# A change to a kernel

A Trainium2 kernel in Tile. Each change is traced through the code before it is run; then its result is given, and at the end why.

## The inputs

From the reference program:

~~~python
D_MODEL = 2048
BATCH = 1
SEQ = 512
DEPTH = 1
DEC_BATCH = 8
DEC_SEQ = 8
PAST_LEN = 512
PAGE_SIZE = 128
RET_HEADS = 4
RET_DK = 256
RET_DV = 256
RET_WIDTH = RET_HEADS * RET_DV
RET_CHUNK = 128
NSA_HEADS = 16
NSA_KV = 4
NSA_REP = NSA_HEADS // NSA_KV
HEAD_DIM = 64
NSA_WIDTH = NSA_HEADS * HEAD_DIM
CMP_LEN = 32
CMP_STRIDE = 16
CMP_HIDDEN = 256
SEL_BLK = 64
SEL_TOPK = 16
WINDOW = 512
WIN_QBLK = 128
SEL_QBLK = 32
SCALE = HEAD_DIM ** -0.5
D_MIX = RET_WIDTH + NSA_WIDTH
SPLITS = (RET_HEADS * RET_DK, RET_HEADS * RET_DK, RET_WIDTH, RET_WIDTH, NSA_WIDTH, 6 * NSA_KV * HEAD_DIM, 3 * NSA_HEADS)
D_IN = sum(SPLITS)
D_FF = 5632
CONV_W = 3
EPS = 1e-6
kernel_name = 'retnet_nsa_hymba_convffn_step'
_drawn_inputs = setup_inputs
def setup_inputs(seed: int = 0) -> dict:
    key = jax.random.key(seed)
    ks = iter(jax.random.split(key, 32))
    def nrm(shape, scale):
        return jax.random.normal(next(ks), shape, jnp.float32) * scale
    n_pages = PAST_LEN // PAGE_SIZE
    n_used = DEC_BATCH * n_pages
    n_pool = n_used + max(1, n_used // 4)
    win_buf = min(WINDOW, PAST_LEN)
    L = DEPTH
    return {
        'x_prompt': nrm((BATCH, SEQ, D_MODEL), 1.0),
        'x_sample': nrm((DEC_BATCH, DEC_SEQ, D_MODEL), 1.0),
        'cache_kv': nrm((L, n_pool, PAGE_SIZE, 4, NSA_KV, HEAD_DIM), 1.0),
        'cache_win': nrm((L, DEC_BATCH, win_buf, 2, NSA_KV, HEAD_DIM), 1.0),
        'state_ret': nrm((L, DEC_BATCH, RET_HEADS, RET_DK, RET_DV), 0.5),
        'state_conv': nrm((L, DEC_BATCH, CONV_W - 1, 2 * D_FF), 1.0),
        'page_table': jax.random.permutation(next(ks), n_pool)[:n_used].reshape(DEC_BATCH, n_pages).astype(jnp.int32),
        'g_attn': 1.0 + nrm((L, D_MODEL), 0.1),
        'w_in': nrm((L, D_MODEL, D_IN), D_MODEL ** -0.5),
        'q_norm': 1.0 + nrm((L, HEAD_DIM), 0.1),
        'k_norm_cmp': 1.0 + nrm((L, HEAD_DIM), 0.1),
        'k_norm_slc': 1.0 + nrm((L, HEAD_DIM), 0.1),
        'k_norm_win': 1.0 + nrm((L, HEAD_DIM), 0.1),
        'cmp_pe': nrm((L, 2, CMP_LEN, HEAD_DIM), 0.5),
        'cmp_w1': nrm((L, 2, CMP_LEN, HEAD_DIM, CMP_HIDDEN), (CMP_LEN * HEAD_DIM) ** -0.5),
        'cmp_b1': nrm((L, 2, CMP_HIDDEN), 0.01),
        'cmp_w2': nrm((L, 2, CMP_HIDDEN, HEAD_DIM), CMP_HIDDEN ** -0.5),
        'cmp_b2': nrm((L, 2, HEAD_DIM), 0.01),
        'ret_gn': 1.0 + nrm((L, RET_HEADS, RET_DV), 0.1),
        'w_out': nrm((L, D_MIX, D_MODEL), D_MIX ** -0.5),
        'g_ffn': 1.0 + nrm((L, D_MODEL), 0.1),
        'w_up': nrm((L, D_MODEL, 2 * D_FF), D_MODEL ** -0.5),
        'conv_w': nrm((L, CONV_W, 2 * D_FF), CONV_W ** -0.5),
        'conv_b': nrm((L, 2 * D_FF), 0.01),
        'w_down': nrm((L, D_FF, D_MODEL), D_FF ** -0.5),
    }
def setup_inputs(seed=0):
    import zlib
    import numpy as np
    out = dict(_drawn_inputs(seed))
    spreads = {}
    factors = {'q_norm': 3.494, 'k_norm_cmp': 8.0, 'cmp_b1': 8.0, 'cmp_b2': 8.0, 'conv_b': 8.0}
    for name, (base, spread) in spreads.items():
        noise = np.random.default_rng([zlib.crc32(name.encode()), seed]).standard_normal(out[name].shape)
        drawn = base * np.exp(spread * noise) if base else spread * noise
        out[name] = __import__('jax').numpy.asarray(drawn.astype(out[name].dtype))
    for name, factor in factors.items():
        out[name] = (out[name] * factor).astype(out[name].dtype)
    return out
~~~

## The kernel

This version passes the check below. Parts that the changes do not touch are left out, as marked.

~~~python
from collections import deque
from contextlib import ExitStack
import numpy as np
import concourse.bass as bass
from concourse import mybir
from concourse.bass import ds
F32 = mybir.dt.float32
F32R = mybir.dt.float32r
I32 = mybir.dt.int32
AF = mybir.ActivationFunctionType
ALU = mybir.AluOpType
AX = mybir.AxisListType
PSUM = bass.MemoryType.PSUM
DRAM = bass.MemoryType.DRAM
NT = 576
NP = 512
HB = 288
D_FF = 5632
EPS = 1e-6
FW = 594
WAIT, NOW = object(), object()
# ... lines 22 to 25 left out
class Stream:
    def __init__(self, k, raw_bufs, ahead):
        self.k = k
        self.raws = {}
        self.raw_order = []
        self.raw_tiles = {}
        self.chunks = []
        self.loaded = 0
        self.prepped = self.split = 0
        self.late = None
        self.used = 0
        self.raw_bufs = raw_bufs
        self.ahead = ahead
        self.parts = {}
        self.last_use = {}
    def add(self, key, ap, shape, sub):
        if key not in self.raws:
            self.raws[key] = (ap, shape)
            self.raw_order.append(key)
# ... lines 45 to 51 stand in the diff
        self.k.nc.sync.dma_start(out=t, in_=ap)
        self.raw_tiles[key] = t
# ... lines 54 to 61 stand in the diff
        lo = self.k.wpool.tile([128, 4, w], F32R, name="wlo", tag="wlo", bufs=self.ahead)
        self.k.nc.scalar.activation(hi, src, AF.Copy)
        self._lo()
        self.late = (hi, lo, src)
        self.parts[self.prepped] = (hi, lo)
        self.prepped += 1
    def _lo(self):
        if self.late:
            hi, lo, src = self.late
            self.k.nc.vector.tensor_tensor(lo, src, hi.bitcast(F32), ALU.subtract)
            self.late = None
# ... lines 73 to 82 stand in the diff
        if j >= self.split:
            self._lo()
        return self.parts.pop(j)
    def prep_to(self, n):
        while self.prepped < min(len(self.chunks), n):
            self._prep()
class Clock:
    def __init__(self):
        self.at = {"pe": 0.0, "dve": 0.0, "act": 0.0, "pool": 0.0, "sync": 0.0}
        self.written, self.read = {}, {}
        self.last = 0.0
    def issue(self, eng, outs, ins, cost, dma=0.0):
# ... lines 95 to 101 left out
        self.at[eng] = t + cost
# ... lines 103 to 111 left out
class Engine:
    def __init__(self, eng, clock, name, cost):
        self._eng, self._clock, self._name, self._cost = eng, clock, name, cost
    def __getattr__(self, f):
# ... lines 116 to 119 left out
        def call(*a, **kw):
            dma = f == "dma_start"
            c = 0.0 if dma else self._cost(f, a, kw)
            outs = [kw["out"] if "out" in kw else a[0]] + [kw[n] for n in ("accum_out",) if n in kw]
# ... lines 124 to 164 left out
        self.gen, self.time, self.last, self.eng, self.done = gen, time, last, "pe", False
class Kern:
# ... lines 167 to 171 left out
        self.threads = []
        self.flags = set()
        self.free = {}
        self.slots = {}
        self.held = set()
    def spawn(self, gen, now=False, first=False):
        k = self.clock
        th = Thread(gen, k.last + 180, k.last)
        self.threads.insert(0, th) if first else self.threads.append(th)
        if now:
            self.step(th)
        return th
    def join(self, *ths):
        while not all(t.done for t in ths):
            yield WAIT
    def step(self, th):
        k = self.clock
        while True:
# ... lines 190 to 214 left out
            else:
                t = k.ready(d) if d != 0 else th.last
# ... lines 217 to 222 left out
    def pump(self):
        k = self.clock.at
        for _ in range(6):
            if max(k["dve"], k["act"]) - k["pe"] > self.backlog:
                return
            for th in list(self.threads):
                if self.runs(th) and self.step(th):
                    break
# ... lines 231 to 244 stand in the diff
            return True
        return False
    def give(self, what):
        self.free[what] += 1
    def act(self, out, in_, func=AF.Copy, **kw):
        return self.nc.scalar.activation(out, in_, func, **kw)
    def sub(self, out, a, b):
        return self.nc.vector.tensor_tensor(out, a, b, ALU.subtract)
    def split(self, hi, lo, src):
        self.act(hi, src)
        self.sub(lo, src, hi.bitcast(F32))
    def split_ps(self, hi, lo, src, p):
        self.held.add(p.tensor.name)
        return self.spawn(self._split(hi, lo, src, p), first=True)
    def split_sb(self, hi, lo, src):
        return self.spawn(self._split(hi, lo, src), first=True)
    def _split(self, hi, lo, src, p=None):
# ... lines 262 to 273 left out
    def tr(self, out, in_):
        k = in_.shape[0]
        self.nc.tensor.transpose(out, in_, self.ident[:k, :k])
    def z(self, name="z"):
        return self.zpool.tile([128, NT], F32, name=name, tag="z")
    def ps(self, tag, shape=(128, 512)):
        t = self.psum.tile(list(shape), F32, name=tag, tag=tag, bufs=PSB[tag])
        self.slots.setdefault(tag, deque(maxlen=PSB[tag])).append(t.tensor.name)
        return t
# ... lines 283 to 289 left out
    def want(self, tag, shape=(128, 512), hold=False):
        yield tag
        while self.slot_free(tag) + 180 > self.clock.at["pe"]:
            yield tag
        t = self.ps(tag, shape)
        if hold:
            self.held.add(t.tensor.name)
        return t
    def done(self, t):
        self.held.discard(t.tensor.name)
    def zp(self):
        free = self.slot_free("zp")
        t = self.ps("zp", (128, 1024))
        self.clock.read[t.tensor.name] = free
        return t
    @staticmethod
    def halves(ps):
        return ps.rearrange("p (a b) -> p a b", a=2)[:, :, :HB]
    @staticmethod
    def h2(t):
# ... lines 310 to 324 stand in the diff
                    last = q == nq - 1 and i == 3
                    for n, (w, x) in enumerate(((hi, ahi), (lo, ahi), (hi, alo))):
                        for h in range(2):
                            self.mm(o[:M, 512 * h:512 * h + HB], w[:, i, :M], x[:, HB * h:HB * h + HB],
                                    first and n == 0, last and n == 2)
                        if n < 2:
                            self.pump()
# ... lines 332 to 338 stand in the diff
        ids = []
        for h in range(len(kts) // 8):
# ... lines 341 to 347 stand in the diff
        for h in range(len(kts) // 8):
            r = kts[8 * h] * 128
            for s in range(2):
                for n, c in enumerate((c0, c1)):
# ... lines 352 to 373 stand in the diff
        nc.vector.memset(self.half, 0.0)
        for h in range(2):
# ... lines 376 to 437 stand in the diff
        if scale is None:
            self.nc.vector.tensor_tensor(self.h2(z[:M]), self.halves(ps)[:M], r, ALU.mult)
        else:
            self.nc.vector.scalar_tensor_tensor(self.h2(z[:M]), self.halves(ps)[:M], scale, r,
                                                op0=ALU.mult, op1=ALU.mult)
        return z
    def gates_done(self, ps):
        nc = self.nc
# ... lines 446 to 448 left out
        self.gsc = self.dram("gsc", (48, 64))
        nc.gpsimd.dma_start(out=self.gsc, in_=z[:48, NP:NT])
        self.gt = self.ppool.tile([128, 4, 48], F32, name="gt")
        yield "pe", z
        p = yield from self.want("fa", hold=True)
# ... lines 454 to 458 left out
    def norms(self, sq, w, sel, n):
# ... lines 460 to 487 left out
        outs = []
# ... lines 489 to 515 left out
    def kv_done(self, kind, gp, ps):
# ... lines 517 to 570 left out
    def add_post(self, gen):
        self.spawn(gen, now=True, first=True)
    def compress(self):
        nc, a = self.nc, self.a
        kv = a["cache_kv"][0].rearrange("n (p t) k g d -> n p t k (g d)", t=2)
        with ExitStack() as es:
# ... lines 577 to 600 left out
            for c in range(2):
# ... lines 602 to 604 left out
                for q in range(5):
                    if q < 4:
                        raws.append(pool.tile([128, 4, 256], F32, name="w1r", tag="pc", bufs=2))
# ... lines 608 to 613 left out
                for ch in range(3):
# ... lines 615 to 622 left out
                    ths = []
                    for s in range(3):
# ... lines 625 to 631 left out
                        for gp in range(2):
# ... lines 633 to 641 left out
                            else:
                                xr = self.z("xr")
# ... lines 644 to 715 left out
    def put_mix(self, kt, c0, src, w):
        hi, lo = self.zr("mh"), self.zr("ml")
# ... lines 718 to 756 left out
    def att_group(self, pool, st, g, dc, blk):
# ... lines 758 to 760 left out
        def load(kind, n):
            ld = pool.tile([128, 512], F32, name="ld", tag="ld", bufs=2)
            if kind == "v":
                nc.sync.dma_start(out=ld[:, :256].rearrange("p (a b) -> p a b", a=4),
                                  in_=self.vs[n, gp].rearrange("p (a b) -> p a b", a=4)[:, :, hs])
            elif kind == "q":
                for s in range(2):
                    nc.sync.dma_start(out=ld[64 * s:64 * s + 64],
                                      in_=self.qs[2 * g + n // 2][64 * (n % 2):64 * (n % 2) + 64])
            else:
                for s in range(2):
                    nc.sync.dma_start(out=ld[64 * s:64 * s + 64], in_=self.ks[n, gp][hs])
            return ld
# ... lines 774 to 891 left out
        ths = []
# ... lines 893 to 906 left out
        self.spawn(self.att_values(pool, st, g, r, half, spans, P, m, ths), first=True)
# ... lines 908 to 922 left out
        self.act(m, m, scale=-1.0)
# ... lines 924 to 969 left out
            st["mix"] = pool.tile([128, 512], F32, name="mx", tag="mx", bufs=2)
# ... lines 971 to 989 left out
            pool = es.enter_context(self.tc.tile_pool(name="dec", bufs=1, side="right"))
            st = {}
            bias = pool.tile([128, 552 + 520], F32, name="bias")
# ... lines 993 to 1088 left out
        self.spawn(self.dec_values(pool, st, b, P, m, late, mr, gd, md), first=True)
    def dec_bias(self, P, p, bias, m, br, hf, w):
# ... lines 1091 to 1093 left out
        add = lambda c0, c1, col: self.nc.vector.tensor_tensor_reduce(
# ... lines 1095 to 1100 left out
    def dec_values(self, pool, st, b, P, m, late, mr, gd, md):
# ... lines 1102 to 1126 left out
        ths = [self.split_ps(pm[0], pm[1], p[:48, :128], p)]
# ... lines 1128 to 1130 left out
        for br in range(2):
# ... lines 1132 to 1135 left out
            c0 = (0, 560)[br]
# ... lines 1137 to 1169 left out
    def ret_done(self, kind, h, half, ps):
        nc = self.nc
        z = self.ev(ps, scale=0.0625 if kind == "k" else None)
        key = (kind, h)
        if half == 0:
            self.rd[key] = self.dram(f"r{kind}{h}", (128, 2 * NT))
        d = self.rd[key]
        if kind in "qk":
            if half == 0:
                self.rx1 = z
                return
            x1 = self.rx1
            yield 0
            t1, t2 = self.z("t1"), self.z("t2")
            tt = nc.vector.tensor_tensor
            tt(t1, x1, self.cos, ALU.mult)
            tt(t2, z, self.sin, ALU.mult)
            tt(t1, t1, t2, ALU.subtract)
            gt = nc.gpsimd.tensor_tensor
            gt(x1, x1, self.sin, ALU.mult)
            gt(z, z, self.cos, ALU.mult)
            gt(z, z, x1, ALU.add)
            nc.gpsimd.dma_start(out=d[:, :NT], in_=t1)
            nc.gpsimd.dma_start(out=d[:, NT:], in_=z)
        else:
            if kind == "g":
                self.act(z, z, AF.Silu)
            nc.gpsimd.dma_start(out=d[:, NT * half:NT * half + NT], in_=z)
        if half == 1:
            self.flags.add(f"r{kind}{h}")
        yield 0
# ... lines 1201 to 1222 left out
    def ret_head(self, pool, h, zeta, bm, xi, dmk, qx):
# ... lines 1224 to 1242 left out
        ths = [self.split_sb(k[0], k[1], kf)]
# ... lines 1244 to 1252 left out
        sm, ths = [], []
        yield "pe", q[1], k[1]
        for j in range(4):
# ... lines 1256 to 1260 left out
            sm.append([pool.tile([128, n], F32R, name=f"s{i}", tag=f"s{i}{j}") for i in range(2)])
# ... lines 1262 to 1312 left out
        of = pool.tile([128, 2, NT], F32, name="of", tag="ld", bufs=3)
# ... lines 1314 to 1362 left out
    def ret_gate(self, pool, h, of):
        while f"rg{h}" not in self.flags:
            yield WAIT
        rg = pool.tile([128, 2, NT], F32, name="rg", tag="ld", bufs=3)
# ... lines 1367 to 1390 left out
    def ret_samples(self, pool, h, S, load_state, kd, sd, vd, bm, qx, of, ths):
# ... lines 1392 to 1422 left out
        ss = pool.tile([64, 1], F32, name="ss", tag="ss")
# ... lines 1424 to 1426 left out
        self.act(ss, ss, AF.Sqrt, scale=1.0 / 256, bias=self.eps[:64])
        yield "dve", ss
        nc.vector.reciprocal(ss, ss)
        nc.vector.tensor_scalar(t, t, ss, None, op0=ALU.mult)
        yield "pe", t
        p = yield from self.want("fa", hold=True)
        for e in range(2):
            self.tr(p[:, 64 * e:64 * e + 64], t[:, 128 * e:128 * e + 128])
        yield "act", p
        self.act(of[:, :, NP:NT], p[:, :128].rearrange("p (e i) -> p e i", e=2))
        self.done(p)
        self.give("samples")
    def ret_state(self, h, b, S, p, load_state):
        sn = self.z("sn")[:, :512]
        yield "dve", p
        self.nc.vector.scalar_tensor_tensor(sn, S[b].rearrange("p a b -> p (a b)"), GAM[h] ** 8, p,
                                            op0=ALU.mult, op1=ALU.add)
        self.done(p)
        self.nc.gpsimd.dma_start(out=self.a["ret_sample"][0, b, h].rearrange("(k p) e -> p k e", p=128),
# ... lines 1446 to 1457 stand in the diff
        nc.vector.tensor_tensor(self.h2(h), self.halves(ps), self.h2(x), ALU.add)
        sq = self.z("sq")
        self.act(sq, h, AF.Square)
        if ot == 0:
# ... lines 1462 to 1470 stand in the diff
        self.acts[kt] = (hi, lo)
    def second_norm(self):
        r = yield from self.norms([self.ssq], NT, self.ones, 2048)
        self.nc.vector.tensor_copy(self.rstd[:, :NP], r[0])
        self.nc.vector.tensor_copy(self.rstd[:, NP:NT], r[1][:, 64:128])
        self.done(r[0])
        self.done(r[1])
    def ffn_consts(self):
        nc, a = self.nc, self.a
        pool = self.fpool
        self.cw = pool.tile([128, 4, 88], F32, name="cw")
# ... lines 1482 to 1491 left out
        src = a["state_conv"][0].rearrange("b r (f p) -> f (b r) p", p=128)
# ... lines 1493 to 1501 left out
        self.U = [[pool.tile([128, FW], F32, name=f"u{i}{s}") for s in range(2)] for i in range(2)]
        for i in range(2):
            for s in range(2):
                nc.gpsimd.memset(self.U[i][s][:, 0:2], 0.0)
        yield 0
    def conv(self, f, s, ps):
        nc = self.nc
        c = 44 * s + f
        U = self.U[f % 2][s]
        r = self.rstd
        tt = nc.vector.tensor_tensor
        d = U[:, NP + 2:FW].rearrange("p (b i) -> p b i", i=10)
        tt(U[:, 2:2 + HB], ps[:, :HB], r[:, :HB], ALU.mult)
        tt(U[:, 2 + HB:2 + NP], ps[:, 512:512 + NP - HB], r[:, HB:NP], ALU.mult)
        tt(d[:, :, 2:10], ps[:, 512 + NP - HB:512 + HB].rearrange("p (b t) -> p b t", b=8),
           r[:, NP:NT].rearrange("p (b t) -> p b t", b=8), ALU.mult)
        nc.gpsimd.tensor_copy(d[:, :, 0:2], self.prev[:, c].rearrange("p (b r) -> p b r", b=8))
        if f % 7 == 0:
# ... lines 1520 to 1555 stand in the diff
        nc.vector.tensor_tensor(h, self.halves(ps), h, ALU.add)
        if last:
            self.spawn(self.store_y(ot))
    def store_y(self, ot):
        nc, a = self.nc, self.a
        h = self.hT[:, ot]
        yt = self.fpool.tile([128, 4, 128], F32, name="yt", tag="yt", bufs=2)
        yd = self.fpool.tile([64, 128], F32, name="yd", tag="yd", bufs=2)
        p = yield from self.want("fa")
        for t in range(4):
            self.tr(p[:, 128 * t:128 * t + 128], h[:, 128 * t:128 * t + 128])
        self.act(yt, p.rearrange("p (a b) -> p a b", a=4))
        yield 0
        p = yield from self.want("f2")
        self.tr(p[:64, :128], h[:, NP:NT])
# ... lines 1571 to 1575 left out
    def run(self):
        tc, nc, a = self.tc, self.nc, self.a
        with ExitStack() as es:
# ... lines 1579 to 1586 left out
            self.acts = [None] * 16
            self.st = Stream(self, 2, 4)
            w_in, w_out, w_up, w_down = a["w_in"][0], a["w_out"][0], a["w_up"][0], a["w_down"][0]
            K16 = list(range(16))
            plan = []
            for kind in ("k_cmp", "v_cmp"):
                for gp in range(2):
                    plan.append(("kv", kind, gp, 5120 + 256 * KIND[kind] + 128 * gp))
            plan.append(("gates", None, None, 6656))
            for gp in range(2):
                for kind in ("k_slc", "k_win", "v_slc", "v_win"):
                    plan.append(("kv", kind, gp, 5120 + 256 * KIND[kind] + 128 * gp))
                for i in range(4):
                    plan.append(("q", 4 * gp + i, None, 4096 + 512 * gp + 128 * i))
            for h in range(4):
                for kind, c0 in (("q", 0), ("k", 1024), ("v", 2048)):
# ... lines 1603 to 1632 stand in the diff
            self.kdec = pp.tile([128, 2, 2, 64], F32, name="kdec")
            self.kcd = [pp.tile([128, 2, 8, 32], F32R, name=f"kcd{i}") for i in range(2)]
            self.kcp = pp.tile([128, 4, 32], F32, name="kcp")
            self.vcp = pp.tile([128, 4, 64], F32, name="vcp")
# ... lines 1637 to 1648 stand in the diff
                    self.add_post(self.gates_done(ps))
                elif p[0] == "q":
# ... lines 1651 to 1714 stand in the diff
        for ot in range(16):
            acts = [self.gs[4 * c + i] for i in range(4)]
            ps, = self.gemm([([downs[c][ot]], 128, [0, 1, 2, 3], acts)])
            self.down_done(ot, ps, c == 10)
        for i in range(4):
            self.gs.pop(4 * c + i)
    def add_down(self, w, c):
        ids = []
        for o2 in range(8):
            ap = w[512 * c:512 * c + 512, 256 * o2:256 * o2 + 256].rearrange("(k p) c -> p k c", p=128)
            for s in range(2):
                ids.append(self.st.add(("down", c, o2), ap, (4, 256), lambda t, s=s: t[:, :, 128 * s:128 * s + 128]))
        return ids
def constants():
    f = np.float32
    c = {"c_ident": np.eye(128, dtype=f)}
# ... lines 1731 to 1759 left out
    same = (i[:, None] // 8 == i[None] // 8) & (i[None] >= i[:, None])
# ... lines 1761 to 1781 left out
    for name, shape in _OUTS:
# ... lines 1783 to 1787 left out
~~~

## The check

Each version is built for the chip and then run in the instruction-level simulator with its race detector on. The run must end, and the outputs must be finite and agree with the reference within bounds. A version can fail by a data race, a semaphore race, a deadlock, NaN or inf, wrong values, a read of memory that it has not written, or a refusal by the build. The simulator fills memory that was never written with NaN and refuses most reads of bytes that still belong to an earlier tile. Tile gives a tile its slot at its first write; tiles of one tag take their slots in the order in which the code first writes them, while other ready work may be reordered; a deadlock over slots is found when the kernel is built.

## Change 1, to the kernel above

~~~diff
--- before.py
+++ after.py
@@ -45,7 +45,7 @@
         self.chunks.append((key, sub))
         self.last_use[key] = len(self.chunks) - 1
         return len(self.chunks) - 1
-    def _load(self):
+    def load(self):
         key = self.raw_order[self.loaded]
         ap, shape = self.raws[key]
         t = self.k.wpool.tile([128] + list(shape), F32, name="raw", tag="raw", bufs=self.raw_bufs)
@@ -54,8 +54,10 @@
         self.loaded += 1
     def _prep(self):
         key, sub = self.chunks[self.prepped]
+        if key not in self.raw_tiles:
+            self._lo()
         while key not in self.raw_tiles:
-            self._load()
+            self.load()
         src = sub(self.raw_tiles[key])
         w = src.shape[-1]
         hi = self.k.wpool.tile([128, 4, w], F32R, name="whi", tag="whi", bufs=self.ahead)
@@ -73,10 +75,7 @@
             self.split += 1
         done = sum(1 for q in self.raw_order[:self.loaded] if self.last_use[q] < self.split)
         while self.loaded < len(self.raw_order) and self.loaded - done < self.raw_bufs:
-            self._load()
-    def start(self):
-        while self.loaded < min(self.raw_bufs, len(self.raw_order)):
-            self._load()
+            self.load()
     def get(self, j):
         if j >= self.prepped:
             self.prep_to(j + 1)
@@ -231,14 +230,16 @@
             else:
                 return
     backlog = 5000.0
-    def drain(self):
+    def until(self, ok):
         idle = 0
-        while self.threads:
+        while not ok():
             th = min(self.threads, key=lambda t: t.time)
             self.clock.at["pe"] = max(self.clock.at["pe"], th.time)
             idle = 0 if self.step(th) else idle + 1
             if idle > 2000 * (len(self.threads) + 1):
                 raise RuntimeError("threads wait for what never comes")
+    def drain(self):
+        self.until(lambda: not self.threads)
     def take(self, what):
         if self.free[what] > 0:
             self.free[what] -= 1
@@ -310,15 +311,16 @@
         return t.rearrange("p (a b) -> p a b", a=2)
     def dram(self, name, shape):
         return self.dpool.tile(list(shape), F32, name=name)
-    def gemm(self, tiles, on_kt=None):
+    def gemm(self, tiles, on_kt=None, before=None, ahead=None):
         outs = [self.zp() for _ in tiles]
         nq = len(tiles[0][0])
         for q in range(nq):
             parts = [self.st.get(t[0][q]) for t in tiles]
             for i in range(4):
+                if before:
+                    before(tiles[0][2][4 * q + i])
                 for t, o, (hi, lo) in zip(tiles, outs, parts):
-                    kts = t[2]
-                    kt = kts[4 * q + i]
+                    kt = t[2][4 * q + i]
                     ahi, alo = self.acts[kt] if t[3] is None else t[3][kt]
                     M = t[1]
                     first = q == 0 and i == 0
@@ -332,7 +334,7 @@
                 if on_kt:
                     on_kt(tiles[0][2][4 * q + i])
                 if i == 3:
-                    self.st.prep_to(max(t[0][q] for t in tiles) + 1 + self.st.ahead)
+                    self.st.prep_to(max(t[0][q] for t in tiles) + 1 + (ahead or self.st.ahead))
                 self.pump()
         return outs
     def add_tile(self, w, kts, c0, M, key):
@@ -341,7 +343,7 @@
             r = kts[8 * h] * 128
             ap = w[r:r + 1024, c0:c0 + M].rearrange("(k p) c -> p k c", p=128)
             for s in range(2):
-                ids.append(self.st.add((key, c0, h), ap, (8, M), lambda t, s=s: t[:, 4 * s:4 * s + 4, :]))
+                ids.append(self.st.add((key, c0, r), ap, (8, M), lambda t, s=s: t[:, 4 * s:4 * s + 4, :]))
         return ids
     def add_pair(self, w, kts, c0, c1, key):
         ids = ([], [])
@@ -352,22 +354,26 @@
                     ap = w[r:r + 1024, c:c + 128].rearrange("(k p) c -> p k c", p=128)
                     ids[n].append(self.st.add((key, c, h), ap, (8, 128), lambda t, s=s: t[:, 4 * s:4 * s + 4, :]))
         return ids
-    def consts(self):
+    def consts(self, xp):
         nc, a, cp = self.nc, self.a, self.cpool
         self.ident = cp.tile([128, 128], F32, name="ident")
-        nc.scalar.dma_start(out=self.ident, in_=a["c_ident"])
-        rows = self.z("rows")[:82, :128]
+        nc.sync.dma_start(out=self.ident, in_=a["c_ident"])
         v = lambda n, p: a[n].rearrange("l (r c) -> (l r) c", c=p)
-        nc.scalar.dma_start(out=rows[0:16], in_=v("g_attn", 128))
-        nc.scalar.dma_start(out=rows[16:32], in_=v("g_ffn", 128))
-        nc.scalar.dma_start(out=rows[32:40], in_=a["ret_gn"].rearrange("l h (r c) -> (l h r) c", c=128))
-        nc.scalar.dma_start(out=rows[40:44], in_=a["cmp_b1"].rearrange("l c (r p) -> (l c r) p", p=128))
+        ga = xp.tile([16, 128], F32, name="ga")
+        nc.scalar.dma_start(out=ga, in_=v("g_attn", 128))
+        rows = self.rows = xp.tile([66, 128], F32, name="rows")
+        load = nc.gpsimd.dma_start
+        load(out=rows[0:16], in_=v("g_ffn", 128))
+        load(out=rows[16:24], in_=a["ret_gn"].rearrange("l h (r c) -> (l h r) c", c=128))
+        load(out=rows[24:28], in_=a["cmp_b1"].rearrange("l c (r p) -> (l c r) p", p=128))
         for i, n in enumerate(("q_norm", "k_norm_slc", "k_norm_win", "k_norm_cmp")):
             for s in range(2):
-                nc.scalar.dma_start(out=rows[44 + i:45 + i, 64 * s:64 * s + 64], in_=a[n])
+                load(out=rows[28 + i:29 + i, 64 * s:64 * s + 64], in_=a[n])
         for s in range(2):
-            nc.scalar.dma_start(out=rows[48:50, 64 * s:64 * s + 64], in_=a["cmp_b2"].rearrange("l c d -> (l c) d"))
-        nc.scalar.dma_start(out=rows[50:82], in_=a["cmp_pe"].rearrange("l c (k t) d -> (l c k) (t d)", t=2))
+            load(out=rows[32:34, 64 * s:64 * s + 64], in_=a["cmp_b2"].rearrange("l c d -> (l c) d"))
+        load(out=rows[34:66], in_=a["cmp_pe"].rearrange("l c (k t) d -> (l c k) (t d)", t=2))
+        self.page = cp.tile([1, 32], I32, name="page")
+        load(out=self.page, in_=a["page_table"].rearrange("b p -> (b p)").rearrange("(o n) -> o n", o=1))
         self.eps = cp.tile([128, 1], F32, name="eps")
         nc.vector.memset(self.eps, EPS)
         self.half = cp.tile([128, 2], F32, name="half")
@@ -376,62 +382,81 @@
             nc.vector.memset(self.half[64 * h:64 * h + 64, h:h + 1], 1.0)
         self.ones = cp.tile([128, 1], F32, name="ones")
         nc.vector.memset(self.ones, 1.0)
-        self.page = cp.tile([1, 32], I32, name="page")
-        nc.scalar.dma_start(out=self.page, in_=a["page_table"].rearrange("b p -> (b p)").rearrange("(o n) -> o n", o=1))
         self.vec = cp.tile([128, 82], F32, name="vec")
         p = self.ps("f2")
-        self.tr(p[:, :82], rows)
-        nc.vector.tensor_copy(self.vec, p[:, :82])
-        self.qg8 = cp.tile([128, 1], F32, name="qg8")
-        nc.vector.tensor_scalar(self.qg8, self.vec[:, 44:45], 0.125, None, op0=ALU.mult)
+        self.tr(p[:, :16], ga)
+        self.act(self.vec[:, :16], p[:, :16])
+    def more_consts(self):
+        p = self.ps("f2")
+        self.tr(p[:, :66], self.rows)
+        self.act(self.vec[:, 16:82], p[:, :66])
+        self.qg8 = self.cpool.tile([128, 1], F32, name="qg8")
+        self.nc.vector.tensor_scalar(self.qg8, self.vec[:, 44:45], 0.125, None, op0=ALU.mult)
     def root(self, out, in_, n):
         self.act(out, in_, AF.Sqrt, scale=1.0 / n, bias=self.eps[:in_.shape[0]])
         self.nc.vector.reciprocal(out, out)
-    def load_x(self):
+    def x_start(self, xp):
         nc, a = self.nc, self.a
-        self.rstd = self.cpool.tile([128, NT], F32, name="rstd")
-        with self.tc.tile_pool(name="xp", bufs=1, side="right") as xp:
-            xs = []
-            for t in range(5):
-                n = 128 if t < 4 else 64
-                x = xp.tile([128, 2048], F32, name=f"x{t}")
-                src = a["x_prompt"][0, 128 * t:128 * t + 128] if t < 4 else a["x_sample"].rearrange("b t d -> (b t) d")
-                nc.sync.dma_start(out=x[:n], in_=src)
-                xs.append(x)
-            self.st.start()
-            ss = xp.tile([128, 5], F32, name="ss")
-            junk = xp.tile([128, 2048], F32, name="junk")
-            for t in range(5):
-                n = 128 if t < 4 else 64
-                nc.vector.scalar_tensor_tensor(junk[:n], xs[t][:n], 1.0, xs[t][:n], op0=ALU.mult, op1=ALU.mult,
-                                               accum_out=ss[:n, t:t + 1])
-            self.xT = []
-            for kt in range(16):
-                p = self.zp()
-                for t in range(5):
-                    n = 128 if t < 4 else 64
-                    self.tr(p[:, 128 * t:128 * t + n], xs[t][:n, 128 * kt:128 * kt + 128])
-                hi = self.apool.tile([128, NT], F32R, name=f"ah{kt}", tag=f"ah{kt}")
-                lo = self.apool.tile([128, NT], F32R, name=f"al{kt}", tag=f"al{kt}")
-                g = self.vec[:, kt:kt + 1]
-                self.act(hi, p[:, :NT], scale=g)
-                nc.vector.scalar_tensor_tensor(lo, p[:, :NT], g, hi.bitcast(F32), op0=ALU.mult, op1=ALU.subtract)
-                self.acts[kt] = (hi, lo)
-                xt = self.z("xt")
-                if kt % 2:
-                    self.act(xt, p[:, :NT])
-                else:
-                    nc.vector.tensor_copy(xt, p[:, :NT])
-                d = self.dram(f"xT{kt}", (128, NT))
-                nc.gpsimd.dma_start(out=d, in_=xt)
-                self.xT.append(d)
-            self.root(ss[:, 0:4], ss[:, 0:4], 2048)
-            self.root(ss[:64, 4:5], ss[:64, 4:5], 2048)
-            p = self.zp()
-            for t in range(5):
-                n = 128 if t < 4 else 64
-                self.tr(p[:, 128 * t:128 * t + n], ss[:n, t:t + 1].to_broadcast([n, 128]))
-            nc.vector.tensor_copy(self.rstd, p[:, :NT])
+        self.xs, self.xT = [], []
+        for b in range(4):
+            c = slice(512 * b, 512 * b + 512)
+            x = xp.tile([128, 4, 512], F32, name=f"x{b}")
+            d = xp.tile([64, 512], F32, name=f"d{b}")
+            nc.sync.dma_start(out=x, in_=a["x_prompt"][0, :, c].rearrange("(t p) c -> p t c", p=128))
+            nc.sync.dma_start(out=d, in_=a["x_sample"].rearrange("b t d -> (b t) d")[:, c])
+            self.xs.append((x, d))
+            if b < 2:
+                self.st.load()
+        self.ss = xp.tile([128, 4, 4], F32, name="ss")
+        self.ssd = xp.tile([64, 4], F32, name="ssd")
+        self.junk = [xp.tile([128, 512], F32, name=f"junk{i}") for i in range(2)]
+    def x_tile(self, kt):
+        nc = self.nc
+        b, i = kt // 4, kt % 4
+        x, d = self.xs[b]
+        p = self.ps("fa")
+        for t in range(4):
+            self.tr(p[:, 128 * t:128 * t + 128], x[:, t, 128 * i:128 * i + 128])
+        if i == 0:
+            self.px = self.ps("f2")
+            for n in range(4):
+                self.tr(self.px[:, 64 * n:64 * n + 64], d[:, 128 * n:128 * n + 128])
+        pd = self.px[:, 64 * i:64 * i + 64]
+        hi = self.apool.tile([128, NT], F32R, name=f"ah{kt}", tag=f"ah{kt}")
+        lo = self.apool.tile([128, NT], F32R, name=f"al{kt}", tag=f"al{kt}")
+        xt = self.z("xt")
+        g = self.vec[:, kt:kt + 1]
+        for src, c in ((p, slice(0, NP)), (pd, slice(NP, NT))):
+            self.act(hi[:, c], src, scale=g)
+            nc.vector.scalar_tensor_tensor(lo[:, c], src, g, hi.bitcast(F32)[:, c], op0=ALU.mult, op1=ALU.subtract)
+            if kt % 2:
+                self.act(xt[:, c], src)
+            else:
+                nc.vector.tensor_copy(xt[:, c], src)
+        self.acts[kt] = (hi, lo)
+        dst = self.dram(f"xT{kt}", (128, NT))
+        nc.gpsimd.dma_start(out=dst, in_=xt)
+        self.xT.append(dst)
+        for t in ([i] if i < 3 else [3, 4]):
+            src, o = (x[:, t], self.ss[:, t, b:b + 1]) if t < 4 else (d, self.ssd[:, b:b + 1])
+            j = self.junk[t % 2][:src.shape[0]]
+            if t % 2:
+                self.act(j, src, AF.Square, accum_out=o)
+            else:
+                nc.vector.scalar_tensor_tensor(j, src, 1.0, src, op0=ALU.mult, op1=ALU.mult, accum_out=o)
+    def x_norm(self):
+        nc = self.nc
+        r = self.cpool.tile([128, 5], F32, name="xr")
+        nc.vector.tensor_reduce(out=r[:, 0:4], in_=self.ss, axis=AX.X, op=ALU.add)
+        nc.vector.tensor_reduce(out=r[:64, 4:5], in_=self.ssd, axis=AX.X, op=ALU.add)
+        self.root(r[:, 0:4], r[:, 0:4], 2048)
+        self.root(r[:64, 4:5], r[:64, 4:5], 2048)
+        p, pd = self.ps("fa"), self.ps("fa")
+        for t in range(4):
+            self.tr(p[:, 128 * t:128 * t + 128], r[:, t:t + 1].to_broadcast([128, 128]))
+        self.tr(pd[:, :64], r[:64, 4:5].to_broadcast([64, 128]))
+        nc.vector.tensor_copy(self.rstd[:, :NP], p)
+        nc.vector.tensor_copy(self.rstd[:, NP:], pd[:, :64])
     def ev(self, ps, M=128, scale=None):
         z = self.z()
         r = self.h2(self.rstd[:M])
@@ -1446,12 +1471,29 @@
                                  in_=sn.rearrange("p (k e) -> p k e", k=2))
         if b + 2 < 8:
             load_state(b + 2)
-    def load_mix(self, kt):
-        hi = self.apool.tile([128, NT], F32R, name=f"ah{kt}", tag=f"ah{kt}")
-        lo = self.apool.tile([128, NT], F32R, name=f"al{kt}", tag=f"al{kt}")
-        self.nc.sync.dma_start(out=hi.bitcast(F32), in_=self.mixh[kt])
-        self.nc.sync.dma_start(out=lo.bitcast(F32), in_=self.mixl[kt])
-        self.acts[kt] = (hi, lo)
+    def slot(self, k):
+        return [self.apool.tile([128, NT], F32R, name=f"a{n}{k}", tag=f"a{n}{k}") for n in "hl"]
+    def load_mix(self, kt, queue):
+        t = self.slot(kt)
+        for x, d in zip(t, (self.mixh[kt], self.mixl[kt])):
+            queue.dma_start(out=x.bitcast(F32), in_=d)
+        self.mixs[kt] = t
+    def load_heads(self):
+        for h in range(4):
+            while f"mix{h}" not in self.flags:
+                yield WAIT
+            for e in range(2):
+                self.load_mix(2 * h + e, self.nc.gpsimd)
+            yield NOW
+    def xload(self, ot, pool, tags):
+        if ot < 16:
+            x = pool.tile([128, NT], F32, name="xr", tag=tags[ot % 2])
+            self.nc.sync.dma_start(out=x, in_=self.xT[ot])
+            return x
+    def part_done(self, ot, ps, x):
+        h = self.z("hx")
+        self.nc.vector.tensor_tensor(self.h2(h), self.halves(ps), self.h2(x), ALU.add)
+        self.nc.gpsimd.dma_start(out=self.xT[ot], in_=h)
     def out_done(self, ot, ps, x):
         nc = self.nc
         h = self.hT[:, ot]
@@ -1462,9 +1504,8 @@
             nc.vector.tensor_copy(self.ssq, sq)
         else:
             nc.vector.tensor_tensor(self.ssq, self.ssq, sq, ALU.add)
-    def split_h(self, kt):
-        hi = self.apool.tile([128, NT], F32R, name=f"ah{kt}", tag=f"ah{kt}")
-        lo = self.apool.tile([128, NT], F32R, name=f"al{kt}", tag=f"al{kt}")
+    def split_h(self, kt, k):
+        hi, lo = self.slot(k)
         g = self.vec[:, 16 + kt:17 + kt]
         self.act(hi, self.hT[:, kt], scale=g)
         self.nc.vector.scalar_tensor_tensor(lo, self.hT[:, kt], g, hi.bitcast(F32), op0=ALU.mult, op1=ALU.subtract)
@@ -1520,36 +1561,51 @@
             self.cst[s] = self.fpool.tile([128, 18, 7], F32, name="cst", tag=f"cst{s}", bufs=1)
         tail = bass.AP(tensor=U.tensor, offset=U[:, NP:NP + 1].offset, ap=[U.ap[0], [10, 9], [1, 2]])
         nc.gpsimd.tensor_copy(self.cst[s][:, :, f % 7].rearrange("p (k r) -> p k r", r=2), tail)
-        C = self.fpool.tile([128, FW - 2], F32, name="C", tag=f"C{s}", bufs=1)
-        w = self.cw
-        self.act(C, U[:, 2:FW], AF.Identity, scale=w[:, 2, c:c + 1], bias=w[:, 3, c:c + 1])
-        for j in range(2):
-            nc.vector.scalar_tensor_tensor(C, U[:, j:j + FW - 2], w[:, j, c:c + 1], C, op0=ALU.mult, op1=ALU.add)
-        if s == 0:
-            self.act(C, C, AF.Silu)
-        return C
-    def tails(self, f, s):
-        nc, a = self.nc, self.a
-        n = f % 7 + 1
-        p = yield from self.want("f2")
-        self.tr(p[:126, :128], self.cst[s].rearrange("p k j -> p (k j)"))
-        t = self.fpool.tile([126, 128], F32, name="ct", tag="ct", bufs=2)
-        self.act(t, p[:126, :128])
-        f0 = (44 * s + f - n + 1) * 128
-        for k in range(18):
-            dst = a["conv_prompt"][0, 0, k] if k < 2 else a["conv_sample"][0, (k - 2) // 2, k % 2]
-            nc.sync.dma_start(out=dst[f0:f0 + 128 * n].rearrange("(j p) -> j p", p=128), in_=t[7 * k:7 * k + n])
-        yield 0
-    def gate_mul(self, f, A, B):
+    def gated(self, f):
         nc = self.nc
+        w, C = self.cw, []
+        for s in range(2):
+            U, c = self.U[f % 2][s], 44 * s + f
+            t = self.fpool.tile([128, FW - 2], F32, name="C", tag=f"C{s}", bufs=1)
+            yield "act", U
+            self.act(t, U[:, 2:FW], AF.Identity, scale=w[:, 2, c:c + 1], bias=w[:, 3, c:c + 1])
+            yield "dve", t
+            for j in range(2):
+                nc.vector.scalar_tensor_tensor(t, U[:, j:j + FW - 2], w[:, j, c:c + 1], t, op0=ALU.mult, op1=ALU.add)
+            if s == 0:
+                yield "act", t
+                self.act(t, t, AF.Silu)
+            C.append(t)
+        A, B = C
         g = self.z("g")
+        yield "dve", A, B
         nc.vector.tensor_tensor(g[:, :NP], A[:, :NP], B[:, :NP], ALU.mult)
         d = lambda t: bass.AP(tensor=t.tensor, offset=t[:, NP + 2:NP + 3].offset, ap=[t.ap[0], [10, 8], [1, 8]])
         nc.vector.tensor_tensor(g[:, NP:NT].rearrange("p (b t) -> p b t", b=8), d(A), d(B), ALU.mult)
         hi = self.fpool.tile([128, NT], F32R, name="gh", tag="gh", bufs=5)
         lo = self.fpool.tile([128, NT], F32R, name="gl", tag="gl", bufs=5)
-        self.split(hi, lo, g)
+        yield "act", g
+        self.act(hi, g)
+        yield "dve", hi
+        self.sub(lo, g, hi.bitcast(F32))
         self.gs[f] = (hi, lo)
+    def tails(self, f, s):
+        nc, a = self.nc, self.a
+        n = f % 7 + 1
+        yield self.cst[s]
+        p = yield from self.want("f2", hold=True)
+        self.tr(p[:126, :128], self.cst[s].rearrange("p k j -> p (k j)"))
+        t = self.fpool.tile([126, 128], F32, name="ct", tag="ct", bufs=2)
+        yield "act", p
+        self.act(t, p[:126, :128])
+        self.done(p)
+        d = self.dram(f"ct{f}{s}", (126, 128))
+        nc.gpsimd.dma_start(out=d, in_=t)
+        cols = slice((44 * s + f - n + 1) * 128, (44 * s + f + 1) * 128)
+        d = d.rearrange("(k j) p -> k j p", j=7)[:, :n]
+        for rows, dst in ((slice(0, 2), a["conv_prompt"][0, 0]),
+                          (slice(2, 18), a["conv_sample"][0].rearrange("b r c -> (b r) c"))):
+            nc.gpsimd.dma_start(out=dst[:, cols].rearrange("k (j p) -> k j p", p=128), in_=d[rows])
     def down_done(self, ot, ps, last):
         nc = self.nc
         h = self.h2(self.hT[:, ot])
@@ -1603,30 +1659,39 @@
                     for half in range(2):
                         plan.append(("ret", kind, (h, half), c0 + 256 * h + 128 * half))
             rg = [("ret", "g", (h, half), 3072 + 256 * h + 128 * half) for h in range(4) for half in range(2)]
-            plan += rg[:6]
+            plan += rg
             jobs = [(p, self.add_tile(w_in, K16, p[3], 48 if p[0] == "gates" else 128, "in")) for p in plan]
-            last_in = (rg[6:], self.add_pair(w_in, K16, rg[6][3], rg[7][3], "in"))
-            KO = list(range(8, 16)) + list(range(8))
             n_up = 44
-            outs = [self.add_pair(w_out, KO, 0, 128, "out")]
-            outs += [self.add_tile(w_out, KO, 128 * o, 128, "out") for o in range(2, 14)]
-            outs.append(self.add_pair(w_out, KO, 14 * 128, 15 * 128, "out"))
-            KU = K16
+            outs = [[self.add_tile(w_out, list(range(k, k + 8)), 128 * o, 128, "out") for o in range(16)]
+                    for k in (8, 0)]
             ups, downs = [], []
             for f in range(44):
-                ups.append([self.add_tile(w_up, KU, c, 128, "up") for c in (128 * f, D_FF + 128 * f)])
+                ups.append([self.add_tile(w_up, K16, c, 128, "up") for c in (128 * f, D_FF + 128 * f)])
                 if f % 4 == 0 and f:
                     downs.append(self.add_down(w_down, f // 4 - 1))
             downs.append(self.add_down(w_down, 10))
-            self.consts()
-            self.load_x()
-            self.st.prep_to(4)
+            self.rstd = self.cpool.tile([128, NT], F32, name="rstd")
+            with tc.tile_pool(name="xp", bufs=1, side="right") as xp:
+                self.consts(xp)
+                self.x_start(xp)
+                self.x_tile(0)
+                self.st.prep_to(1)
+                self.x_tile(1)
+                def before(kt):
+                    if kt + 2 < 16:
+                        self.x_tile(kt + 2)
+                    if kt % 4 == 1:
+                        self.st.prep_to(kt // 4 + 2)
+                p, ids = jobs.pop(0)
+                ps, = self.gemm([(ids, 128, K16, None)], before=before, ahead=1)
+                self.x_norm()
+                self.more_consts()
             mid = es.enter_context(ExitStack())
             self.ppool = mid.enter_context(tc.tile_pool(name="nsa", bufs=1, side="right"))
             pp = self.ppool
             self.spool = pp
-            self.cos = pp.tile([128, NT], F32, name="cos")
-            self.sin = pp.tile([128, NT], F32, name="sin")
+            self.cos = pp.tile([128, NT], F32, name="cos", tag="cos")
+            self.sin = pp.tile([128, NT], F32, name="sin", tag="sin")
             nc.sync.dma_start(out=self.cos, in_=a["c_cos"])
             nc.sync.dma_start(out=self.sin, in_=a["c_sin"])
             self.qdec = pp.tile([128, 8, 64], F32, name="qdec")
@@ -1637,12 +1702,16 @@
             self.qs, self.ks, self.vs, self.vdec, self.xcs, self.rd = {}, {}, {}, {}, {}, {}
             self.mixh = [self.dram(f"mixh{k}", (128, NT)) for k in range(16)]
             self.mixl = [self.dram(f"mixl{k}", (128, NT)) for k in range(16)]
-            for b in range(8):
-                nc.gpsimd.dma_start(out=a["win_sample"].rearrange("l b t k g d -> (l b) t (k g d)")[b, 0:504],
-                                    in_=a["cache_win"][0, b, 8:512].rearrange("t k g d -> t (k g d)"))
+            self.add_post(self.kv_done(p[1], p[2], ps))
             self.spawn(self.background())
-            for p, ids in jobs:
-                ps, = self.gemm([(ids, 48 if p[0] == "gates" else 128, K16, None)])
+            self.mixs = {}
+            for n, (p, ids) in enumerate(jobs):
+                last = n == len(jobs) - 1
+                if last:
+                    self.until(lambda: "dec" in self.flags)
+                    self.spawn(self.load_heads())
+                ps, = self.gemm([(ids, 48 if p[0] == "gates" else 128, K16, None)],
+                                on_kt=(lambda kt: kt < 8 or self.load_mix(kt, nc.sync)) if last else None)
                 if p[0] == "kv":
                     self.add_post(self.kv_done(p[1], p[2], ps))
                 elif p[0] == "gates":
@@ -1651,64 +1720,64 @@
                     self.add_post(self.q_done(p[1], ps))
                 else:
                     self.add_post(self.ret_done(p[1], *p[2], ps))
-            ps = self.gemm([(ids, 128, K16, None) for ids in last_in[1]])
-            for p, o in zip(last_in[0], ps):
-                self.add_post(self.ret_done(p[1], *p[2], o))
-            self.drain()
             if self.stop == "mix":
+                self.drain()
                 for k in range(16):
                     for n, d in (("mixh", self.mixh), ("mixl", self.mixl)):
                         nc.sync.dma_start(out=self.dbg[n][k], in_=d[k])
                 return
+            x = [self.xload(ot, pp, ("cos", "sin")) for ot in range(2)]
+            for ot in range(16):
+                ps, = self.gemm([(outs[0][ot], 128, list(range(8, 16)), self.mixs)])
+                self.part_done(ot, ps, x.pop(0))
+                x.append(self.xload(ot + 2, pp, ("cos", "sin")))
+            self.drain()
             mid.close()
-            for kt in KO:
-                self.load_mix(kt)
-            self.finish(es, outs, ups, downs, KO)
+            self.finish(es, outs[1], ups, downs)
     def background(self):
         yield from self.compress()
         yield from self.attend()
         yield from self.decode()
         yield from self.retention()
-    def finish(self, es, outs, ups, downs, KO):
+    def finish(self, es, outs, ups, downs):
         tc, nc, a = self.tc, self.nc, self.a
         self.fpool = es.enter_context(tc.tile_pool(name="ffn", bufs=1, side="right"))
         self.hT = self.fpool.tile([128, 16, NT], F32, name="hT")
-        self.ssq = self.z("ssq")
+        self.ssq = self.fpool.tile([128, NT], F32, name="ssq", tag="C0", bufs=1)
         self.spawn(self.ffn_consts())
         self.cst = [None, None]
-        def xload(ot):
-            x = self.z("xr")
-            nc.sync.dma_start(out=x, in_=self.xT[ot])
-            return x
-        x0, x1 = xload(0), xload(1)
-        ps = self.gemm([(ids, 128, KO, None) for ids in outs[0]])
-        self.out_done(0, ps[0], x0)
-        self.out_done(1, ps[1], x1)
-        for ot in range(2, 14):
-            x = xload(ot)
-            ps, = self.gemm([(outs[ot - 1], 128, KO, None)])
-            self.out_done(ot, ps, x)
-        self.drain()
-        x0, x1 = xload(14), xload(15)
-        ps = self.gemm([(ids, 128, KO, None) for ids in outs[13]])
-        for kt in range(14):
-            self.split_h(kt)
-        self.out_done(14, ps[0], x0)
-        self.out_done(15, ps[1], x1)
-        self.split_h(14)
-        self.split_h(15)
-        self.spawn(self.second_norm())
+        x = [self.xload(ot, self.fpool, ("x0", "C1")) for ot in range(2)]
+        K16 = list(range(16))
+        for ot in range(16):
+            free = (lambda kt: kt < 7 and self.split_h(kt + 8, kt)) if ot == 15 else None
+            ps, = self.gemm([(outs[ot], 128, K16[:8], self.mixs)], on_kt=free)
+            self.out_done(ot, ps, x.pop(0))
+            x.append(self.xload(ot + 2, self.fpool, ("x0", "C1")))
+            if ot < 8:
+                self.split_h(ot, ot + 8)
+        self.split_h(15, 7)
+        norm = self.spawn(self.second_norm(), first=True)
         self.gs = {}
-        self.drain()
-        K16 = list(range(16))
+        win = a["win_sample"].rearrange("l b t k g d -> (l b) t (k g d)")
+        rest, ths = None, []
         for f in range(44):
-            C = [self.conv(f, s, self.gemm([(ups[f][s], 128, K16, None)])[0]) for s in range(2)]
-            self.gate_mul(f, *C)
+            for s in range(2):
+                ps, = self.gemm([(ups[f][s], 128, K16, None)])
+                if f == 0 and s == 0:
+                    self.until(lambda: norm.done and not self.threads)
+                self.conv(f, s, ps)
+            self.until(lambda: rest is None or rest.done)
+            rest = self.spawn(self.gated(f), first=True)
             if f % 7 == 6 or f == 43:
                 for s in range(2):
                     self.spawn(self.tails(f, s))
+            if 2 <= f < 18:
+                b, t = (f - 2) // 2, 252 * (f % 2)
+                nc.gpsimd.dma_start(out=win[b, t:t + 252],
+                                    in_=a["cache_win"][0, b, 8 + t:260 + t].rearrange("t k g d -> t (k g d)"))
             if f % 4 == 0 and f:
                 self.down(f // 4 - 1, downs)
+        self.until(lambda: rest.done)
         self.down(10, downs)
         self.drain()
     def down(self, c, downs):
~~~

### Trace

1. The hunks, in order.
 - `Stream`: `_load` becomes `load`; `_prep` calls `_lo()` when the raw is missing; `start` goes. Tags `raw`, `whi`, `wlo`.
 - `drain` becomes `until(ok)`.
 - `gemm` gains `before`, `ahead`.
 - `add_tile` keys by row `r`.
 - `consts`/`more_consts`: `ga`, `rows` in `xp`, `vec` filled in two parts.
 - `load_x` becomes `x_start`, `x_tile`, `x_norm` (PSUM tags `fa`, `f2`).
 - `slot`, `load_mix`, `load_heads`, `xload`, `part_done`; `split_h(kt, k)`.
 - `conv` shortened, `gated` a thread; `tails` goes through DRAM.
 - `run`/`finish`: w_out in two halves, tags `cos`/`sin`, `C0`/`C1`/`x0`, window copies moved.

2. Stream. Could a third raw be loaded while two are unread? `x_start` loads two. `_prep` on a missing key first runs `_lo()`, so every earlier chunk is split, and the later `hi` and `lo` reads of the old raws are already emitted. Slots free in order. The `_lo` refill keeps `self.loaded - done < self.raw_bufs`.

3. Keys. `outs` calls `add_tile` with kts 8..15, then 0..7: `r` = 1024, then 0. With `h` both would have keyed as 0 and shared a raw; with `r` they differ. Consumption order: jobs, outs[0], outs[1], ups with downs after f = 4, 8, ...; this matches the add order.

4. Constants. `rows` shrinks by 16: g_ffn 0:16, ret_gn 16:24, b1 24:28, norms 28:32, b2 32:34, pe 34:66, all 66×128 written. The transpose goes to `vec[:, 16:82]`, so `vec` columns 44 and 16+kt keep their meaning. `x_tile` needs only columns 0:16, written from `ga` ([16,128] with `ident[:16,:16]`). `more_consts` runs inside the `with` of `xp` and before `kv_done` is posted.

5. First gemm. `x_tile(0)` and `(1)` precede it; `before(kt)` for kt = 0..13 makes tiles 2..15. At kt = 0 `acts[0]` exists, at kt = 7 tile 7 dates from kt = 5, at kt = 15 tile 15 from kt = 13. Chunks: `prep_to(1)`, then kt = 1 gives 2, kt = 5 gives 3, kt = 13 asks 5; `get` closes a late `lo`. No threads exist, so `pump` is empty.

6. `px` in `f2` lives over four `x_tile` calls. At kt = 4 a new `f2` is made; all reads of the old one (i = 3) are emitted by then, so even one buffer drains. `fa` likewise: in `x_norm`, `pd` is made before `p` is copied, but that copy does not depend on `pd`.

7. Norm data. `ss[:, t, b]` gets t = i for i = 0..3 and each b: 16 columns; `ssd` gets t = 4 at i = 3 for each b. The reduce over the innermost axis yields [128,4]; `r[64:,4]` is never read. The transposes read `r[:64,4:5]` for the samples. ScalarE may square and accumulate; the Trainium skill's page on activation tables says the accumulator output adds along the free dim.

8. Space. `xp`: 4×8 KiB + 4×2 KiB + 2×2 KiB + about 1 KiB, near 45 KiB, against 48 KiB before. `fpool` gains `x0` (2304 bytes) only; its total cannot be formed.

9. Last input gemm. `until(lambda: "dec" in self.flags)`: who sets `dec` and `mix{h}`? The setting lines are left out; nothing printed shows them, nor that they are absent. If set after the `put_mix` calls, the DRAM reads follow the writes in code order and Tile adds the waits.

10. `load_heads` writes new `ah0..7` tiles possibly while this gemm still has matmuls on the old `acts[0..7]`. Does that corrupt or lock? The new tile takes its slot at first write, after the old tile's last accessor; the remaining matmuls need weights and `zp`, nothing behind that DMA. Other engines' ready work may pass it. No cycle. For kt ≥ 8, `load_mix(kt, nc.sync)` comes after that kt's three products.

11. Does retention starve? Head 3 waits for `rg3`, which is posted after the last gemm; `until` stops at `dec`, earlier. `drain()` after the first w_out half completes all heads, so `mixs[0..7]` exist before `finish`.

12. First half. `xload` into `cos`/`sin`: the readers of `cos` are `ret_done` for q and k; at least sixteen v and g jobs and the `until` lie between. `x.pop(0)` is read by `part_done(ot)` before `xload(ot + 2)` takes that tag. `xload(16)` returns None and is never popped. `part_done` writes `xT[ot]`; `finish` reads it later through the same DRAM tile, tracked.

13. Second half. `split_h(ot, ot + 8)` for ot 0..7 takes slots 8..15, whose mix tiles were last read in the first half. At ot = 15, `free` for kt 0..6 splits rows 8..14 into slots 0..6 after that kt's matmuls; `out_done(14)` is already emitted. `split_h(15, 7)` comes last. All sixteen `acts` exist.

14. `ssq` in `C0` is read by `second_norm`; `gated(0)` first writes `C0` after `until(norm.done and not self.threads)`. The last `x` on `C1` is read in `out_done(15)`. `cw`, `prev` and `U` are complete by the same `until`, before `conv(0, 0)`.

15. `gated`. `conv(f+2)` rewrites `U[f%2]`; `gated(f)` is forced done before `gated(f+1)` is spawned. `down(c)` at f = 4c+4 needs `gs[4c+3]`, finished before `gated(4c+4)`. Five `gh` slots hold four plus the new one. The last `until(rest.done)` covers f = 43.

16. `tails` evaluates `self.cst[s]` late; can `conv(7, s)` replace it first? Between lie a 16-kt gemm with 48 pumps and a few short steps. That order is likely, not enforced by a line. A bare tile yield goes to `k.ready(d)`, whose body is left out. For f = 43, n = 2: columns 2..6 of `cst` are read unwritten in the transpose, an operand this hunk does not alter; only `[:, :n]` reaches the outputs. Column bounds: 44s+42 to 44s+44.

17. `win`: f = 2..17 gives b = 0..7, rows 0:252 and 252:504, sources 8:260 and 260:512. Complete and disjoint.

18. Weighing. No certain fault was found. The riskiest new access is `load_heads` taking `ah0..7` during the last gemm, closed by the slot being given at first write after the old readers. The residual doubt lies in unseen flag lines and the `cst` timing. The forecast is a pass.

Verdict before the run: it passes the check (chance of passing: 68 in 100).

### Result

The version passed the check.

## Why change 1 passed

A near version deadlocked:

~~~text
DeadlockException: Deadlock detected!
Tile raw_15218 (needed by I-15219, InstDMACopy from kernel.py::127) is waiting for a slot of tag 'raw' (without tag= or offset=, a tile's tag is its name) of pool 'w' (bufs=2); all of that tag's slots are held by raw_14884, raw_15001.
If the tiles on a line above must be live at the same time, raise bufs= for their tag or give some of them another tag.
  line 1851, in kernel: with _tile.TileContext(nc) as tc:
~~~

From that version to this one (the hunks that bear on the fault; 6 others are left out):

~~~diff
--- before.py
+++ after.py
@@ -342,5 +344,5 @@
             ap = w[r:r + 1024, c0:c0 + M].rearrange("(k p) c -> p k c", p=128)
             for s in range(2):
-                ids.append(self.st.add((key, c0, h), ap, (8, M), lambda t, s=s: t[:, 4 * s:4 * s + 4, :]))
+                ids.append(self.st.add((key, c0, r), ap, (8, M), lambda t, s=s: t[:, 4 * s:4 * s + 4, :]))
         return ids
     def add_pair(self, w, kts, c0, c1, key):
~~~

The easiest place to break was the two `raw` slots under w_out's two passes. `outs` calls `add_tile` for rows 8..15, then 0..7, with the same `c0`. `add` registers a raw only `if key not in self.raws` and moves `last_use` to the newest chunk. Keyed by `r`, the passes get 1024 and 0, so each raw is finished after two chunks.

The near version keyed by `h`, which is 0 in both. Both passes then shared one raw, with last chunks in the second pass. In the first pass the third column's key is missing, so `while key not in self.raw_tiles` loads a third raw, while the first two columns' raws await readers that come only after it. That fits the message: one raw waits while `raw_14884` and `raw_15001` hold both slots. The message names no keys, so this pairing is likely, not proven. The shared entry also kept the first pass's `ap`, so the second would have read rows from 1024 (not run).

The kernel before the change had `h` too, but `add_tile` covered all sixteen row tiles in one call, so `h` was 0 and 1. The rule comes from code and message: a slot frees after its tile's last reader. The build stopped, so nothing reached a chip.

The trace in hindsight. The forecast was right. Step 3 decided it: 1024 then 0, and under `h` "both would have keyed as 0 and shared a raw". It did not go on to the slot deadlock.

Step 12 is false: "at least sixteen v and g jobs". After the last k job the plan holds two v jobs (head 3) and eight g jobs, ten in all; the conclusion stands.

Steps 9 to 11 rested on left-out lines for `dec` and `mix{h}`; the run ended, so those flags are set. Step 16's doubts about `cst` timing and unwritten columns caused no failure in this run; no printed line enforces that order.

To carry over. When one weight matrix is streamed in two passes over different rows, check that the cache key names the rows actually loaded; a key counted within each call merges the passes and holds a buffer until the later one.
